# A change to a kernel

A Trainium2 kernel in raw Bass. Each change is traced through the code before it is run; then its result is given, and at the end why.

## The inputs

From the reference program:

~~~python
D_MODEL = 1024
BATCH = 1
SEQ = 1024
DEPTH = 1
DEC_BATCH = 8
DEC_SEQ = 4
PAST_LEN = 4096
PAGE_SIZE = 128
C_CONV = D_MODEL
CONV_WIDTH = 31
N_HEADS = 8
QK_NOPE = 128
QK_ROPE = 64
V_DIM = 128
Q_LORA = 384
KV_LORA = 256
ROPE_THETA = 10000.0
Q_BLOCK = 128
ATTN_SCALE = (QK_NOPE + QK_ROPE) ** -0.5
D_FF = 2816
FFN_CONV_WIDTH = 3
DN_ALPHA = (2.0 * DEPTH) ** 0.25
DN_BETA = (8.0 * DEPTH) ** -0.25
LN_EPS = 1e-5
RMS_EPS = 1e-6
SPLIT_Q = 2 * C_CONV
SPLIT_KV = SPLIT_Q + Q_LORA
SPLIT_KR = SPLIT_KV + KV_LORA
SPLIT_GATE = SPLIT_KR + QK_ROPE
IN_WIDTH = SPLIT_GATE + 2 * D_MODEL
POOL_NUM, POOL_DEN = 5, 4
kernel_name = 'hybrid_conformer_mla_convffn_deepnorm_step'
~~~

The reference program's inputs, by name, type and shape:

~~~text
x_prompt: float32 [1, 1024, 1024]
x_sample: float32 [8, 4, 1024]
cache_kv_latent: float32 [1, 320, 128, 256]
cache_k_rope: float32 [1, 320, 128, 64]
state_conv: float32 [1, 8, 30, 1024]
state_ffn_conv: float32 [1, 8, 2, 5632]
page_table: int32 [8, 32]
w_in: float32 [1, 1024, 4800]
b_in: float32 [1, 4800]
conv_dw_w: float32 [1, 31, 1024]
conv_dw_b: float32 [1, 1024]
conv_ln_g: float32 [1, 1024]
conv_ln_b: float32 [1, 1024]
w_conv_out: float32 [1, 1024, 1024]
q_norm_g: float32 [1, 384]
w_uq: float32 [1, 384, 1536]
kv_norm_g: float32 [1, 256]
w_uk: float32 [1, 256, 8, 128]
w_uv: float32 [1, 256, 8, 128]
w_mla_out: float32 [1, 1024, 1024]
w_mix_out: float32 [1, 1024, 1024]
ln1_g: float32 [1, 1024]
ln1_b: float32 [1, 1024]
w_up: float32 [1, 1024, 5632]
ffn_dw_w: float32 [1, 3, 5632]
ffn_dw_b: float32 [1, 5632]
w_down: float32 [1, 2816, 1024]
ln2_g: float32 [1, 1024]
ln2_b: float32 [1, 1024]
~~~

## The kernel

This version passes the check below. Parts that the changes do not touch are left out, as marked.

~~~python
from contextlib import ExitStack
import numpy as np
import concourse.bass as bass
from concourse import mybir
F32 = mybir.dt.float32
F32R = mybir.dt.float32r
BF16 = mybir.dt.bfloat16
I32 = mybir.dt.int32
ALU = mybir.AluOpType
ACT = mybir.ActivationFunctionType
AX = mybir.AxisListType
P = 128
D = 1024
S = 1024
NB, NT = 8, 4
NS = NB * NT
T = S + NS
CW = 31
FW = 3
H = 8
DN, DR, DV = 128, 64, 128
QL, KL = 384, 256
# ... lines 23 to 25 left out
SCALE = (DN + DR) ** -0.5
# ... lines 27 to 30 left out
C_KR = C_KV + KL
C_G = C_KR + DR
NEG = -1.0e30
MT = D // P
CH = T // 3
# ... lines 36 to 39 left out
V_A, V_GL, V_Q, V_KV, V_KR = 0, 8, 16, 19, 21
V_GA, V_GB, V_CB, V_LG, V_LB, V_QG, V_KG, V_FB = 22, 30, 38, 46, 54, 62, 65, 67
# ... lines 42 to 44 left out
def program(nc, A, O):
    ctx = ExitStack()
    with ctx:
        base0 = (nc.sbuf_base + 63) // 64 * 64
        top = nc.sbuf_usable_end
        def at(name, shape, dt, off):
            size = int(np.prod(shape[1:])) * (2 if dt == BF16 else 4)
            assert base0 + off + size <= top, (name, base0 + off + size, top)
            return nc.alloc_sbuf_tensor_at(name, shape, dt, offset=base0 + off)
        def sem(name):
            return ctx.enter_context(nc.semaphore(name))
        ident = at("ident", [P, P], F32, 0)
# ... lines 57 to 65 left out
        R0 = 4480
# ... lines 67 to 73 left out
        N3 = N2 + 2 * H
# ... lines 75 to 92 left out
        Z = R1 + 4 * XB
# ... lines 94 to 109 left out
        ps6 = ctx.enter_context(nc.psum_tensor("ps6", [P, 6, 512], F32))
        psx = [ps6[:, 0:3, :], ps6[:, 3:6, :]]
        pst = ctx.enter_context(nc.psum_tensor("pst", [P, 2, 512], F32))
        def acc(j):
            return psx[j % 2][:, :, 0:CH]
        def dram(name, shape):
            return nc.dram_tensor(name, shape, F32, kind="Internal").ap()
# ... lines 117 to 127 left out
        X0 = R1
# ... lines 129 to 158 left out
        qsr = at("qsr", [P, H, NS], F32, Z + 26112)
        cnr = at("cnr", [NS, KL], F32, Z + 27136)
        mnew = at("mnew", [H * NT, NB, NS], F32, Z + 28160)
        cnT = at("cnT", [P, 2, NS], F32, Z + 29184)
        krT = at("krT", [P, NS], F32, Z + 29440)
# ... lines 164 to 168 left out
        rinv = at("rinv", [P, 8], F32, Z + 29856)
        HT = H * NT
# ... lines 171 to 179 stand in the diff
        qlr = at("qlr", [P, 2, KL], F32, A0 + 40960)
        selb = at("selb", [P, NB, HT], F32, A0 + 40960)
# ... lines 182 to 188 stand in the diff
        lsg = at("lsg", [P, 2, NB], F32, A0 + 50688)
        ltg = at("ltg", [P, NB], F32, A0 + 50752)
        fac = at("fac", [P, NB], F32, A0 + 50816)
        nmb = at("nmb", [NB, HT], F32, A0 + 50880)
        dfb = at("dfb", [NB, 4, HT], F32, A0 + 51008)
        efb = at("efb", [NB, 4, HT], F32, A0 + 51520)
        tfb = at("tfb", [NB, 4, HT], F32, A0 + 52032)
        lfb = at("lfb", [NB, HT], F32, A0 + 52544)
        rfb = at("rfb", [NB, HT], F32, A0 + 52672)
        ffb = at("ffb", [NB, 4, HT], F32, A0 + 52800)
        qall = at("qall", [P, 3, NB, HT], F32, A0 + 55552)
        pn = at("pn", [NS, HT], F32, Z + 31904)
# ... lines 201 to 206 left out
        wuvp = at("wuvp", [P, 2, H * DV], F32, A0 + 16384)
# ... lines 208 to 335 left out
        qr_t = sem("q_rope_terms")
# ... lines 337 to 351 left out
        wuv_in = sem("w_uv_in")
        c_in_q = [[sem(f"cache{j}_in{g}") for g in range(4)] for j in range(2)]
        k_in = [sem(f"cache_rope_in{g}") for g in range(4)]
        ql_t = sem("w_uk_or_sample_down_parts_in_psum")
        ql_r = sem("w_uk_or_sample_down_parts_read")
        ql_p = sem("q_latent_done")
# ... lines 358 to 365 stand in the diff
        nw_done = sem("new_scores_done")
# ... lines 367 to 373 stand in the diff
        cm_v = sem("combine_steps_vector")
        cm_a = sem("combine_steps_scalar")
# ... lines 376 to 462 left out
        w_in_v = A["w_in"].rearrange("l (k p) c -> p (l k) c", p=P)
        w_co_v = A["w_conv_out"].rearrange("l (k p) c -> p (l k) c", p=P)
        def slot3(t, n):
            return t[:, n % t.shape[1], :].rearrange("p (k c) -> p k c", c=P)
        def split(x):
            return x.rearrange("p (c n) -> p c n", n=CH)
# ... lines 469 to 476 stand in the diff
        CV = count("d p q a b v e f " + " ".join(f"u{k} n{k}" for k in range(MT)))
        CS = count(" ".join(f"sq{m}" for m in range(MT)) + " sd br0 br1 br2 " + " ".join(f"x{k}" for k in range(MT)))
# ... lines 479 to 492 left out
        T_ADD0, T_HI0, T_LO0 = (max(x.values()) for x in (VS, AS, GS))
        RR_IN0, F_IN0 = 16 * MT, [48, 32, 32, 32] + 4 * [8 * MT]
# ... lines 495 to 501 stand in the diff
        BN = {str(t): n for t, n in ((0, 2), (1, 4), (8, 6), (2, 8), (3, 10), (4, 15), (5, 16), (6, 17), (7, 18))}
        PA = count(" ".join(f"c11{t}" for t in range(TH)) + " u23 u20 u43 u21 u40 u22 u41 u42 "
                   + " ".join(f"c12{t}" for t in range(TH)) + " u30 u31 c220 u32 c221 u33 c222 c223 "
                   + " ".join(f"c21{t}" for t in range(TH)))
        p_bank = (pst[:, :, :], ps6[:, 0:2, :], ps6[:, 2:4, :], ps6[:, 4:6, :])
# ... lines 507 to 509 left out
        d_bank = ((ps6[:, 2, :], ps6[:, 3, :], ps6[:, 0, :], ps6[:, 1, :]),
                  (pst[:, 0, :], pst[:, 1, :], ps6[:, 4, :], ps6[:, 5, :]))
        d_tile = lambda e, t: d_bank[e % 2][t]
# ... lines 513 to 523 stand in the diff
        def score_block(i):
            n = (i + 1) * P
# ... lines 526 to 532 left out
        def _(sp):
# ... lines 534 to 536 left out
            for t in range(9):
# ... lines 538 to 543 left out
                if t < 8:
                    sp.dma_start(xrow[t % 4][:, :], A["x_prompt"][0, t * P:(t + 1) * P, :]).then_inc(x_in[t % 4], 16)
                else:
                    sp.dma_start(xrow[0][0:NS, :], A["x_sample"].rearrange("b t c -> (b t) c")).then_inc(x_in[0], 16)
                if t == 0:
                    sp.dma_start(ident[:, :], A["c_ident"]).then_inc(c_in, 16)
            row = lambda v: v.rearrange("l (r p) -> (l r) p", p=P)
            rows = [(0, row(A["b_in"][:, 0:C_KR])), (V_GA, row(A["b_in"][:, C_G:])),
# ... lines 552 to 556 left out
            for c, w, f in kr_parts:
                sp.dma_start(vrow[V_KR:V_KR + 1, c:c + w], A["b_in"][:, C_KR + f:C_KR + f + w]).then_inc(v_in, 16)
# ... lines 559 to 564 left out
            sp.dma_start(maskc[:, :], A["c_mask"]).then_inc(c2_in, 16)
            for t in (2, 3):
                load(t, w_in_v[:, :, gate_cols[t]:gate_cols[t] + P])
            sp.dma_start(wrow[:, :], A["w_mix_out"][0, 0:P, :]).then_inc(wr_in, 16)
# ... lines 569 to 580 left out
            for m in range(1, MT):
# ... lines 582 to 590 left out
                sp.dma_start(wrow[:, :], A["w_mix_out"][0, m * P:(m + 1) * P, :]).then_inc(wr_in, 16)
# ... lines 592 to 765 left out
            def y_store(t):
                n = tile_n(t)
                dst = O["y_p"][0, t * P:(t + 1) * P, :] if t < 8 else O["y_s"].rearrange("b t c -> (b t) c")
# ... lines 769 to 836 left out
        def _(act):
            def hi(n):
                act.wait_ge(raw_in[n % RAW], 16 * (n // RAW + 1))
                act.wait_ge(w_used, n + 1)
                nc.scalar.activation(whi[:, n % HL, :], wraw[:, n % RAW, :], ACT.Copy).then_inc(hi_done, 1)
# ... lines 842 to 876 left out
            for m in range(MT):
                s = m % 2
                past = lambda t: 1 if m >= CSUM and t % 2 == 0 else 0
                for t in range(4):
# ... lines 881 to 901 left out
                    elif t == 1:
                        if m == MT - 2:
                            act.wait_ge(ffn_out, TW_OUT)
                        nc.scalar.activation(split(sg[s][:, :]), acc(1), ACT.Sigmoid,
                                             bias=vec[:, m + V_GL:m + V_GL + 1]).then_inc(free[1], 1)
# ... lines 907 to 953 left out
            def swish(m):
# ... lines 955 to 957 left out
                step(f"x{m}", nc.scalar.activation(tmp[m % 2][:, :], u[:, m, :], ACT.Silu, scale=vec[:, V_LG + m:V_LG + m + 1],
                                                   bias=vec[:, V_LB + m:V_LB + m + 1]))
# ... lines 960 to 1083 left out
            def act_second_rope(h):
                act.wait_ge(proj_done, 2 * h + 1)
                for to, p0, n in ((0, DR, DR), (DR, DR + 32, 32), (DR + 32, DR, 32)):
                    ins = nc.scalar.activation(split(qrb[to:to + n, :]), psx[0][p0:p0 + n, :, 0:CH], ACT.Copy, scale=SCALE)
# ... lines 1088 to 1096 left out
            def act_exp_row(h, i):
# ... lines 1098 to 1100 left out
                nc.scalar.activation(prob_block(i, pbuf[i % 3][:, 0:n]), score_block(i), ACT.Exp, bias=nmx[:, i:i + 1],
                                     accum_out=rs[:, i:i + 1]).then_inc(free[i % 2], 1)
# ... lines 1103 to 1120 left out
            def act_head(h, s, more, i2):
# ... lines 1122 to 1153 left out
                else:
# ... lines 1155 to 1157 left out
                    for r in range(4):
                        act.wait_ge(ql_t, r + 1)
                        nc.scalar.activation(wukT[:, 2 * r:2 * r + 2, :, :].rearrange("p h k n -> p (h k n)"),
                                             psx[r // 2][:, r % 2, :], ACT.Copy).then_inc(ql_r, 1)
                act_out(h, 3)
            act.sem_inc(o_read, 2)
# ... lines 1164 to 1169 left out
            with act.Fori(0, H // 2 - 1) as i:
                for s in range(2):
                    act_head(2 * i + s, s, True, i)
# ... lines 1173 to 1228 stand in the diff
            act.wait_ge(cm_p, 3)
            nc.scalar.activation(olr[:, 0, :], psx[1][:, 0, 0:KL], ACT.Copy).then_inc(cm_a, 1)
            values_hi((MT - 1,), slice(EARLY, S))
            act.wait_ge(cm_p, 4)
            nc.scalar.activation(ol[:, 0, :, :].rearrange("p h (b t) -> p b h t", b=NB),
                                 pst[:, 0, 0:NB * HT].rearrange("p (b h t) -> p b h t", h=H, b=NB), ACT.Copy).then_inc(cm_a, 1)
# ... lines 1235 to 1247 left out
            def said(ins, sem_, name, table):
                told[name] = told.get(name, 0) + 1
                assert len(told) == table[name], name
                ins.then_inc(sem_, 1)
            def step(name, ins):
                said(ins, l1_s, name, AS)
            def square(m):
# ... lines 1255 to 1258 left out
                dst = tmp[m % 2] if m else stat
# ... lines 1260 to 1272 left out
            def biased(c, k, dst):
                return nc.scalar.activation(dst[:, k, part3(c)], res[:, k, part3(c)], ACT.Identity,
                                            bias=vec[:, V_L1B + k:V_L1B + k + 1])
# ... lines 1276 to 1308 left out
            def first_tap(q, v):
                f = q + v * FT
                tap, bias = fwv[:, f:f + 1], vec[:, V_FB + f:V_FB + f + 1]
# ... lines 1312 to 1323 left out
                nc.scalar.activation(hb[v][:, S:].rearrange("p (b t) -> p b t", t=NT), se[v][:, :, 0:NT], ACT.Identity,
                                     bias=bias, scale=tap).then_inc(tap_done, 1)
            def small(q, v):
# ... lines 1327 to 1333 left out
                new = ue[v][:, FW - 1 + S:].rearrange("p (b t) -> p b t", t=NT)
# ... lines 1335 to 1395 left out
            def state_rows_out():
# ... lines 1397 to 1400 left out
                for g, n in ((SG - 2, P), (SG - 1, srows(SG - 1)), (SG, 2 * FT * (FW - 1))):
                    ins = nc.scalar.activation(fout[0:n, g, :], p_rows[0:n, 1, (g - 4) * P:(g - 3) * P], ACT.Copy)
# ... lines 1403 to 1496 left out
        def _(pool):
            pool.sem_inc(lo_done, RAW)
            def lo(n):
                pool.wait_ge(hi_done, n + 1)
                nc.gpsimd.tensor_tensor(wlo[:, n % HL, :], wraw[:, n % RAW, :], whi[:, n % HL, :].bitcast(F32),
                                        ALU.subtract).then_inc(lo_done, 1)
# ... lines 1503 to 1518 left out
            def x_tile(k):
# ... lines 1520 to 1526 left out
                if k:
                    first = tmp[0] if k == 1 else stat
                    nc.gpsimd.tensor_tensor(stat[:, :], first[:, :], tmp[k % 2][:, :], ALU.add).then_inc(x_sum, 1)
# ... lines 1530 to 1585 left out
                                            whi[:, n % HL, 0:w].bitcast(F32), ALU.subtract).then_inc(lo_done, 1 + h % 2)
            kv_rows = A["cache_kv_latent"].rearrange("l g (a r) c -> (l g a) (r c)", r=8)
# ... lines 1588 to 1599 stand in the diff
            pool.wait_ge(idx_done, 4)
            pool.wait_ge(w_used, N2 + HL + 2 * H)
            pool.wait_ge(orow_out[0], 32 * 5)
            pool.wait_ge(orow_out[1], 32 * 4)
            for g in range(4):
                gather_rope(0, g)
# ... lines 1606 to 1609 left out
            gather_latent(0, 3)
            for b in range(1, NB):
# ... lines 1612 to 1626 stand in the diff
                if m == 0:
# ... lines 1628 to 1632 left out
            def low(c):
                for k in (1, 3, 5, 7):
                    if k < 4:
# ... lines 1636 to 1638 left out
                        nc.gpsimd.tensor_scalar(res[:, k, part3(c)], res[:, k, part3(c)], vec[:, V_L1B + k:V_L1B + k + 1],
                                                None, ALU.add).then_inc(l1_g, 1)
# ... lines 1641 to 1698 left out
        def _(dve):
# ... lines 1700 to 1712 left out
            with dve.Fori(0, MT // 2) as i:
                for s in range(2):
# ... lines 1715 to 1735 left out
                    rows = gs_ext[s][:, :, :]
# ... lines 1737 to 1740 left out
                    half = [0, 0]
                    for k_ in range(CW):
                        for x in range(2):
# ... lines 1744 to 1748 left out
                            dst = um[:, x * 512:(x + 1) * 512] if k_ == CW - 1 else pst[:, x, :]
# ... lines 1750 to 1752 left out
                        if k_ == 0:
                            after(k)
                            last = link(nc.vector.reduce_sum(um[:, S:], prod[:, :, :, :].rearrange("p b t k -> p (b t) k"),
                                                             axis=AX.X))
# ... lines 1757 to 1903 left out
            def dve_values(h, r):
                dve.wait_ge(proj_hi, 5 * h + (4 + r))
                rows = slice(2 * r, 2 * r + 2)
# ... lines 1907 to 1955 left out
            dve.sem_inc(pt_lo, 2)
# ... lines 1957 to 1964 left out
            for g in range(4):
                nc.vector.tensor_scalar(idx[:, :, g], ptb[:, :], 16.0, part[:, g:g + 1],
                                        ALU.mult, ALU.add).then_inc(idx_done, 1)
            dve_head(H - 2, 0, True, H // 2 - 1)
            dve_head(H - 1, 1, False, H // 2 - 1)
            dve.wait_ge(pv_done, 4 * H + 1)
# ... lines 1971 to 1979 stand in the diff
            dve.wait_ge(ql_p, 1)
            nc.vector.tensor_copy(qlr[:, 1, :], psx[0][:, 1, 0:KL]).then_inc(ql_c, 1)
# ... lines 1982 to 2047 stand in the diff
            maxes, sums = (pst[0:NB, 0, k * P:(k + 1) * P] for k in range(2))
            nc.vector.tensor_reduce(out=nmb[:, :], in_=maxes.rearrange("b (j q) -> b q j", q=HT), axis=AX.X, op=ALU.min
                                    ).then_inc(cm_v, 1)
            dve.wait_ge(cm_v, 2)
            over_groups = lambda x: x[:, :].unsqueeze(1).to_broadcast([NB, 4, HT])
            nc.vector.tensor_tensor(dfb[:, :, :], over_groups(nmb), maxes.rearrange("b (j q) -> b j q", q=HT), ALU.subtract
                                    ).then_inc(cm_v, 1)
            dve.wait_ge(cm_a, 1)
            nc.vector.tensor_tensor(tfb[:, :, :], efb[:, :, :], sums.rearrange("b (j q) -> b j q", q=HT), ALU.mult
                                    ).then_inc(cm_v, 1)
            dve.wait_ge(cm_v, 4)
            nc.vector.reduce_sum(lfb[:, :], tfb[:, :, :].rearrange("b j q -> b q j"), axis=AX.X).then_inc(cm_v, 1)
# ... lines 2060 to 2077 left out
            nc.vector.tensor_copy(olr[:, 1, :], psx[1][:, 1, 0:KL]).then_inc(cm_v, 1)
            dve.wait_ge(cm_p, 4)
            nc.vector.tensor_copy(ol[:, 1, :, :].rearrange("p h (b t) -> p b h t", b=NB),
                                  pst[:, 1, 0:NB * HT].rearrange("p (b h t) -> p b h t", h=H, b=NB)).then_inc(cm_v, 1)
# ... lines 2082 to 2092 left out
            for m in range(MT):
                dve.wait_ge(w_used, N3 + m + HL + 1)
# ... lines 2095 to 2101 left out
                nc.vector.tensor_tensor(mt[m % 2][:, :], mt[m % 2][:, :], stg[m % 2][:, :], ALU.add).then_inc(mg_done, 1)
# ... lines 2103 to 2107 left out
            def step(name, ins):
                told[name] = 1
                assert len(told) == VS[name], name
                ins.then_inc(l1_v, 1)
# ... lines 2112 to 2245 left out
            def a_sum(x):
# ... lines 2247 to 2249 left out
                if e == 2:
                    dve.wait_ge(dn2_in[k % CR], DN2_IN0[k % CR] + 16 * (k // CR + 1))
                    ins = nc.vector.tensor_tensor(kept, raw, a_raw2(k), ALU.add)
                elif e == 3:
                    dve.wait_ge(ml_done, F_LO0 + x - KH + 1)
                    ins = nc.vector.tensor_tensor(kept, kept, raw, ALU.subtract)
                else:
                    dve.wait_ge(l1_v, SUM0 + x - 3 * KH + 1)
                    ins = nc.vector.tensor_tensor(raw, raw, kept, ALU.subtract)
# ... lines 2259 to 2264 left out
            dve.sem_inc(h_chain, 12)
            dve.sem_inc(f_done, 1)
# ... lines 2267 to 2296 left out
            def step(name, ins):
                said[name] = 1
                assert len(said) == YV[name], name
                ins.then_inc(y_v, 1)
            def add(name, out, a, b):
                added[name] = 1
                assert len(added) == PA[name], name
                nc.vector.tensor_tensor(out, a, b, ALU.add).then_inc(p_add, 1)
# ... lines 2305 to 2325 left out
            def second_row_end(t):
                dve.wait_ge(p_add, PA[f"u3{t}"])
                add(f"c22{t}", acc_c[:, t, :], acc_a[:, t, :], acc_c[:, t, :])
            def second_row(t):
                dve.wait_ge(y_t, 6 * TH + t + 1)
                dve.wait_ge(p_add, PA[f"c22{t}"])
                add(f"c21{t}", acc_a[:, t, :], d_tile(6, t), acc_a[:, t, :])
            def y_part(t, h):
                return halves_of(t)[h] if t < 8 else d_tile(4, h)[0:NS, :]
            def y_out_of(t, h):
                return halves_of(t)[h] if t < 8 else yrow[0:NS, h * NH:(h + 1) * NH]
# ... lines 2337 to 2343 stand in the diff
                    dve.wait_ge(p_add, PA[f"c2{h + 1}{t - TH}"])
                return nc.vector.bn_stats(bst[t][0:n, h, :], y_part(t, h))
# ... lines 2346 to 2351 left out
            def normalise(t):
# ... lines 2353 to 2358 left out
                for h in (1, 0):
                    ins = nc.vector.scalar_tensor_tensor(out=y_out_of(t, h), in0=y_part(t, h), scalar=mv[t][0:n, 0:1],
# ... lines 2361 to 2369 left out
            for x in range(2, NX):
# ... lines 2371 to 2379 left out
                if x == 20:
                    nc.vector.reduce_sum(spick[:, :], ident[:, :].rearrange("p (r q) -> p q r", q=NS), axis=AX.X).then_inc(ql_c, 1)
# ... lines 2382 to 2407 left out
        def _(pe):
# ... lines 2409 to 2725 left out
            pe.sem_inc(t_done, 3)
            pe.sem_inc(pv_done, 1)
# ... lines 2728 to 2740 left out
            pe.wait_ge(ql_r, 4)
# ... lines 2742 to 2744 left out
            for half in range(2):
                for x in range(4):
                    h = 4 * half + x
                    last = nc.tensor.matmul(psx[0][x * NS:(x + 1) * NS, half, 0:KL], qsn[:, h, :],
                                            wukT[:, h, :, :].rearrange("p k n -> p (k n)"), start=True, stop=True)
            last.then_inc(ql_p, 1)
            pe.wait_ge(ql_r, 5)
            pe.wait_ge(ql_c, 3)
            for half in range(2):
# ... lines 2754 to 2865 stand in the diff
                    for w in (whi, wlo):
                        nc.tensor.matmul(psx[0][:, c, 0:CH], slot3(w, N3)[:, k, :], vth[:, k, part3(c)],
                                         start=k == 0 and w is whi, stop=False)
            def mla_lo(cs_, ks):
                for k in ks:
                    pe.wait_ge(vl_done, max(MT // 2 + 1 if 2 in cs_ else 0, k + (1 if k < MT // 2 else 2)))
                    for c in cs_:
                        last = nc.tensor.matmul(psx[0][:, c, 0:CH], slot3(whi, N3)[:, k, :], vtl[:, k, part3(c)],
                                                start=False, stop=k == KT - 1)
                return last
            pe.wait_ge(lo_done, N3 + RAW + 1)
            mla_hi(0, range(KT))
            prob_turn(NB - 1, psx[1])
# ... lines 2879 to 2885 stand in the diff
            pe.wait_ge(cm_v, 9)
            pe.wait_ge(or_done, NB)
            for half in range(2):
                for x in range(4):
                    b = 4 * half + x
                    last = nc.tensor.matmul(psx[1][x * HT:(x + 1) * HT, half, 0:KL], selb[:, b, :], orw[:, b, :],
# ... lines 2892 to 2901 left out
            pe.wait_ge(wuv_in, 16)
# ... lines 2903 to 2925 left out
            def step(name, ins):
                told[name] = 1
                assert len(told) == PS[name], name
                ins.then_inc(l1_p, 1)
# ... lines 2930 to 3157 left out
    new = np.full((NS, NB, H, NT), NEG, np.float32)
# ... lines 3159 to 3165 left out
def kernel(**inputs):
# ... lines 3167 to 3169 left out
    arrays, ins, outs = {}, {}, {}
# ... lines 3171 to 3175 left out
        ins[name] = nc.dram_tensor(f"in_{name}", a.shape, mybir.dt.from_np(a.dtype), kind="ExternalInput").ap()
    for name, shape in _OUTS:
        outs[name] = nc.dram_tensor(f"out_{name}", shape, F32, kind="ExternalOutput").ap()
# ... lines 3179 to 3181 left out
~~~

## The check

Each version is built for the chip and then run in the instruction-level simulator with its race detector on. The run must end, and the outputs must be finite and agree with the reference within bounds. A version can fail by a data race, a semaphore race, a deadlock, NaN or inf, wrong values, a read of memory that it has not written, or a refusal by the build. The simulator fills memory that was never written with NaN and refuses most reads of bytes that still belong to an earlier tile.

## Change 1, to the kernel above

~~~diff
--- before.py
+++ after.py
@@ -171,9 +171,11 @@
         NTL = PAST // P
         cb = [at(f"cb{j}", [P, NTL, KL], F32, X0 + j * 32768) for j in range(2)]
         A0 = U0 + XB
-        ctb = [at(f"ct{g}", [P, 2, 512], F32, (R0 + 8192 + g * 4096, R0 + 16384 + g * 4096, A0 - 16384 + g * 4096)[g // 2 if g < 4 else 2])
-               for g in range(8)]
-        kt = [at(f"kt{p}", [P, 2, 2, P], F32, A0 + 16384 + p * 2048) for p in range(4)]
+        QD, LB, RB = 32, KL // 32, DR // 32
+        ctb = [at(f"ct{g}", [P, LB, NTL // 4, QD], F32, (R0 + 8192, R0 + 24576, A0, A0 + 8192)[g]) for g in range(4)]
+        ctr = at("ctr", [P, RB, NTL, QD], F32, A0 + 16384)
+        qrl = [at(f"qrl{x}", [P, NB, LB // 2, HT], F32, (R0 + 20480, R0 + 36864)[x]) for x in range(2)]
+        qrr = at("qrr", [P, NB, RB, HT], F32, X0 + 65536)
         kb = at("kb", [P, NTL, DR], F32, A0 + 32768)
         orw = at("orw", [P, NB, KL], F32, A0 + 24576)
         px = at("px", [P, 8, P], F32, A0 + 40960)
@@ -182,7 +184,6 @@
         olr = at("olr", [P, 2, KL], F32, A0 + 41984)
         vsr = at("vsr", [P, 2, DV], F32, A0 + 40960)
         ex = at("ex", [P, 2 * 512 + NS], F32, A0 + 45056)
-        qc = [at(f"qc{j}", [P, 4, HT], F32, A0 + 49408 + j * 512) for j in range(2)]
         sn = at("sn", [P, NS], F32, A0 + 50432)
         mxc = at("mxc", [P, 2], F32, A0 + 50560)
         nmg = at("nmg", [P, NB], F32, A0 + 50624)
@@ -358,8 +359,6 @@
         ql_c = sem("q_latent_read")
         qc_done = sem("sample_queries_set")
         ct_done = sem("cache_transposed")
-        ct_a = sem("cache_copied_by_scalar")
-        ct_v = sem("cache_copied_by_vector")
         sc_done = sem("sample_scores_done")
         mf_done = sem("sample_max_done")
         ex_done = sem("sample_exp_done")
@@ -367,7 +366,6 @@
         nw_read = sem("new_scores_read")
         spt_done = sem("sample_prob_transposed")
         spt_a = sem("sample_prob_copied_by_scalar")
-        spt_v = sem("sample_prob_copied_by_vector")
         spv_done = sem("sample_pv_steps")
         or_done = sem("sample_out_copied")
         cm_p = sem("combine_steps_tensor")
@@ -469,8 +467,6 @@
         gate_cols = (0, D, C_G + D, C_G)
         PVB = (0, 1, 1, 0)
         kr_parts = ((0, 64, 0), (64, 32, 32), (96, 32, 0))
-        def place(j, u):
-            return psx[(j + u) % 2]
         def count(names):
             return {name: k + 1 for k, name in enumerate(names.split())}
         STEPS = 5 + 2 * CW + 3
@@ -495,7 +491,7 @@
         S3_0, SUM0, RS0, RD0 = T_ADD0 + 8, T_ADD0 + 8 + KH, T_HI0 + 8, T_LO0 + 4
         RS = {n: RS0 + j + 1 for j, n in enumerate(("11", "22", "samples", "12", "21"))}
         TW_IN, TW_C, TW_OUT = 32 * KH, 4 * KH, 16 * KH
-        UP_V0, UP_A0, F_HI0, F_LO0, SP_T0, SP_C0 = MT, MT, 2 * MT + 1, MT, 4, 6
+        UP_V0, UP_A0, F_HI0, F_LO0, SP_T0, SP_C0 = MT, MT, 2 * MT + 1, MT, 4, 11
         part3 = lambda c: slice(c * CH, (c + 1) * CH)
         Y_TURN = (0, 1, 8, 2, 3, 4, 5, 6, 7)
         YV = count(" ".join(f"s{t} a{t} r{t} b{t}0 b{t}1" for t in Y_TURN))
@@ -513,11 +509,16 @@
         d_parts = lambda e: d_bank[(e + 1) % 2][TH - 1]
         halves_of = lambda t: ((acc_b[:, t, :], acc_d[:, t, :]) if t < TH else
                                (acc_a[:, t - TH, :], acc_c[:, t - TH, :]))
-        TURN = [g + (g >= 4) for g in range(8)]
-        A_CHUNK, A_PAIR, A_ALL = (1, 3, 4, 5, 6, 8, 9, 11), {0: 2, 2: 7, 3: 10}, 11
-        V_CHUNK, V_PAIR, V_ALL = (1, 2, 3, 5, 6, 7, 8, 9), {1: 4}, 9
+        S4 = ps6[:, 1:5, 0:NTL // 4 * QD]
+        Q_SETS = 7
         W = psx[1][:, 2, :]
         EARLY = 2 * CH
+        def set_in_psum(x):
+            return (ps6[:, 2 + x // 2, x % 2 * 256:(x % 2 + 1) * 256] if x < LB else ps6[:, 0, (x - LB) * 256:(x - LB + 1) * 256]
+                    ).rearrange("p (h b t) -> p b h t", h=H, b=NB)
+        def query_set(x):
+            return (qrl[x // (LB // 2)][:, :, x % (LB // 2), :] if x < LB else qrr[:, :, x - LB, :]
+                    ).rearrange("p b (h t) -> p b h t", h=H)
         def key_parts(i):
             n = (i + 1) * P
             return [(0, n)] if n <= 512 else [(0, n // 2), (n // 2, n)] if i == 4 else [(0, 512), (512, n)]
@@ -1173,56 +1174,47 @@
             act_head(H - 2, 0, True, H // 2 - 1)
             act_head(H - 1, 1, False, H // 2 - 1)
             act.wait_ge(pv_done, 4 * H + 1)
-            def chunk_a(b, j, g):
-                act.wait_ge(ct_done, 8 * b + (g + 1))
-                nc.scalar.activation(ctb[g][:, 0, :], place(j, TURN[g])[:, 0, :], ACT.Copy).then_inc(ct_a, 1)
-                if g // 2 in A_PAIR and g % 2 == 0:
-                    nc.scalar.activation(kt[g // 2][:, :, :, :].rearrange("p c w n -> p (c w n)"), psx[0][:, 2, :], ACT.Copy
-                                         ).then_inc(ct_a, 1)
             def act_exp(b):
                 act.wait_ge(mf_done, 3 * b + 3)
+                if b:
+                    act.wait_ge(spt_done, b)
+                by_slot = lambda x: x.rearrange("p (t i k) -> p i t k", i=4, k=QD)
+                nc.scalar.activation(by_slot(ex[:, 0:1024]), S4.rearrange("p i (t k) -> p i t k", k=QD), ACT.Exp,
+                                     bias=nmg[:, b:b + 1], accum_out=lsg[:, 0, b:b + 1])
+                nc.scalar.activation(ex[:, 1024:], sn[:, :], ACT.Exp, bias=nmg[:, b:b + 1],
+                                     accum_out=lsg[:, 1, b:b + 1]).then_inc(ex_done, 1)
+            def prob_copies(b, turned):
                 act.wait_ge(spt_done, b + 1)
-                nc.scalar.activation(ex[:, 0:1024], pst[:, :, :].rearrange("p r n -> p (r n)"), ACT.Exp,
-                                     bias=nmg[:, bass.ds(b, 1)],
-                                     accum_out=lsg[:, 0, bass.ds(b, 1)])
-                nc.scalar.activation(ex[:, 1024:], sn[:, :], ACT.Exp, bias=nmg[:, bass.ds(b, 1)],
-                                     accum_out=lsg[:, 1, bass.ds(b, 1)]).then_inc(ex_done, 1)
-            def prob_a(b, turned):
-                act.wait_ge(spt_done, b + 2)
-                nc.scalar.activation(px[:, 0:4, :].rearrange("p t q -> p (t q)"), turned[:, 0, :], ACT.Copy
-                                     ).then_inc(spt_a, 1)
+                if b:
+                    act.wait_ge(spv_done, b)
+                for x in range(2):
+                    ins = nc.scalar.activation(px[:, 4 * x:4 * x + 4, :].rearrange("p t q -> p (t q)"), turned[:, x, :], ACT.Copy)
+                    if x == 0:
+                        ins.then_inc(spt_a, 1)
+                nc.scalar.activation(pn[:, :], W[0:NS, 288:288 + HT], ACT.Copy).then_inc(spt_a, 1)
             def values_hi(ks, cols):
                 for k in ks:
                     nc.scalar.activation(vth[:, k, cols], vt[:, k, cols], ACT.Copy).then_inc(vh_done, 1)
-            def act_sample(b, j, first=False, last=False):
-                chunk_a(b, j, 0)
-                chunk_a(b, j, 1)
-                if not first:
-                    act_exp(b - 1)
-                chunk_a(b, j, 2)
-                chunk_a(b, j, 3)
-                if not first:
-                    prob_a(b - 1, place(j, 4))
-                for g in range(4, 8):
-                    chunk_a(b, j, g)
-                    if last and g in (4, 7):
-                        act.wait_ge(spv_done, 2 * (NB - 1))
-                        values_hi(range(g - 4, g) if g == 4 else range(4, MT), slice(0, EARLY))
             act.wait_ge(ql_p, 1)
             nc.scalar.activation(qlr[:, 0, :], psx[0][:, 0, 0:KL], ACT.Copy).then_inc(ql_r, 1)
             act.wait_ge(ql_p, 2)
             nc.scalar.activation(qall[:, 1, :, :].rearrange("p b (h t) -> p b h t", h=H),
                                  pst[:, 1, 0:H * NS].rearrange("p (h b t) -> p b h t", h=H, b=NB), ACT.Copy).then_inc(ql_r, 1)
-            act_sample(0, 0, True)
-            hi(N3)
-            hi(N3 + 1)
-            with act.Fori(0, NB // 2 - 1) as i:
-                act_sample(2 * i + 1, 1)
-                act_sample(2 * i + 2, 0)
-            act_sample(NB - 1, 1, last=True)
-            act_exp(NB - 1)
-            act.dma_start(wuvp[:, :, :], A["w_uv"][0].rearrange("(k p) h n -> p k (h n)", p=P)).then_inc(wuv_in, 16)
-            prob_a(NB - 1, psx[1])
+            act.wait_ge(ql_p, 3)
+            for x in range(LB // 2):
+                nc.scalar.activation(query_set(x), set_in_psum(x), ACT.Copy).then_inc(ql_r, 1)
+            nc.scalar.activation(query_set(LB), set_in_psum(LB), ACT.Copy).then_inc(ql_r, 1)
+            for b in range(NB):
+                act_exp(b)
+                if b == NB - 1:
+                    act.dma_start(wuvp[:, :, :], A["w_uv"][0].rearrange("(k p) h n -> p k (h n)", p=P)).then_inc(wuv_in, 16)
+                    hi(N3 + 1)
+                prob_copies(b, pst if b < NB - 1 else psx[1])
+                if b == 0:
+                    hi(N3)
+                if b == NB - 2:
+                    act.wait_ge(spv_done, NB - 1)
+                    values_hi(range(MT), slice(0, EARLY))
             act.wait_ge(cm_v, 3)
             nc.scalar.activation(efb[:, :, :], dfb[:, :, :], ACT.Exp).then_inc(cm_a, 1)
             values_hi(range(MT - 1), slice(EARLY, S))
@@ -1588,12 +1580,12 @@
             kr_rows = A["cache_k_rope"].rearrange("l g (a r) c -> (l g a) (r c)", r=8)
             def gather_rope(b, g):
                 if b:
-                    pool.wait_ge(ct_done, 8 * (b - 1) + 2 * g + 1)
+                    pool.wait_ge(ct_done, 5 * (b - 1) + 1)
                 pool.indirect_dma_start(kb[:, 8 * g:8 * g + 8, :].rearrange("p t c -> p (t c)"), None, kr_rows,
                                         bass.IndirectOffsetOnAxis(ap=idx[:, b, g:g + 1], axis=0)).then_inc(k_in[g], 16)
             def gather_latent(b, g):
                 if b >= 2:
-                    pool.wait_ge(spv_done, 2 * (b - 2) + 1 + g // 2)
+                    pool.wait_ge(spv_done, b - 1)
                 pool.indirect_dma_start(cb[b % 2][:, 8 * g:8 * g + 8, :].rearrange("p t c -> p (t c)"), None, kv_rows,
                                         bass.IndirectOffsetOnAxis(ap=idx[:, b, g:g + 1], axis=0)
                                         ).then_inc(c_in_q[b % 2][g], 16)
@@ -1612,15 +1604,14 @@
                 if b == 1:
                     for g in range(4):
                         gather_latent(b, g)
-                for g in range(3):
+                for g in range(4):
                     gather_rope(b, g)
                 if b > 1:
                     for g in range(4):
                         gather_latent(b, g)
-                gather_rope(b, 3)
                 if b == 2:
                     lo(N3)
-                    lo(N3 + 1)
+            lo(N3 + 1)
             for n in range(N3 + 2, N5 + 2):
                 lo(n)
                 m = n - N4 - 1
@@ -1971,9 +1962,6 @@
             hbt = lambda x: x.rearrange("p (h b t) -> p b h t", h=H, b=NB)
             nc.vector.tensor_copy(qall[:, 2, :, :].rearrange("p b (h t) -> p b h t", h=H),
                                   hbt(qsr[:, :, :].rearrange("p h n -> p (h n)"))).then_inc(ql_c, 1)
-            for j in range(2):
-                nc.vector.memset(qc[j][DR:P, 2, :], 0.0).then_inc(qc_done, 1)
-                nc.vector.memset(qc[j][0:DR, 3, :], 0.0).then_inc(qc_done, 1)
             nc.vector.memset(krT[DR:P, :], 0.0).then_inc(qc_done, 1)
             nc.vector.memset(sn[:, :], NEG).then_inc(qc_done, 1)
             nc.vector.reduce_sum(sel[:, :], ident[:, :].rearrange("p (r q) -> p q r", q=HT), axis=AX.X).then_inc(ql_c, 1)
@@ -1982,66 +1970,44 @@
             dve.wait_ge(ql_p, 2)
             nc.vector.tensor_copy(qall[:, 0, :, :].rearrange("p b (h t) -> p b h t", h=H),
                                   hbt(pst[:, 0, 0:H * NS])).then_inc(ql_c, 1)
-            def queries(b, j):
-                at_b = lambda x: x.rearrange("p o n -> p (o n)")
-                nc.vector.tensor_copy(qc[j][:, 0:2, :], qall[:, 0:2, bass.ds(b, 1), :].rearrange("p k o n -> p k (o n)")
-                                      ).then_inc(qc_done, 1)
-                nc.vector.tensor_copy(qc[j][0:DR, 2, :], at_b(qall[0:DR, 2, bass.ds(b, 1), :])).then_inc(qc_done, 1)
-                nc.vector.tensor_copy(qc[j][DR:P, 3, :], at_b(qall[DR:P, 2, bass.ds(b, 1), :])).then_inc(qc_done, 1)
-            def chunk_v(b, j, g):
-                dve.wait_ge(ct_done, 8 * b + (g + 1))
-                nc.vector.tensor_copy(ctb[g][:, 1, :], place(j, TURN[g])[:, 1, :]).then_inc(ct_v, 1)
-                if g // 2 in V_PAIR and g % 2 == 0:
-                    nc.vector.tensor_copy(kt[g // 2][:, :, :, :].rearrange("p c w n -> p (c w n)"), psx[0][:, 2, :]
-                                          ).then_inc(ct_v, 1)
-            def new_scores(b, first):
+            def turn_rope(b):
+                if b:
+                    dve.wait_ge(sc_done, b)
+                for g in range(4):
+                    dve.wait_ge(k_in[g], 16 * (b + 1))
+                nc.vector.transpose(ctr[:, :, :, :], kb[:, :, :].rearrange("p t (j k) -> p j t k", k=QD)).then_inc(ct_done, 1)
+            def turn_latent(b, g):
+                dve.wait_ge(c_in_q[b % 2][g], 16 * (b // 2 + 1))
+                nc.vector.transpose(ctb[g][:, :, :, :], cb[b % 2][:, 8 * g:8 * g + 8, :].rearrange("p t (j k) -> p j t k", k=QD)
+                                    ).then_inc(ct_done, 1)
+            def new_scores(b):
                 dve.wait_ge(nw_done, b + 1)
-                if not first:
+                if b:
                     dve.wait_ge(ex_done, b)
-                nc.vector.tensor_tensor(sn[0:HT, :], W[0:HT, 256:256 + NS],
-                                        mnew[:, bass.ds(b, 1), :].rearrange("p o n -> p (o n)"), ALU.add).then_inc(nw_read, 1)
+                nc.vector.tensor_tensor(sn[0:HT, :], W[0:HT, 256:256 + NS], mnew[:, b, :], ALU.add).then_inc(nw_read, 1)
                 dve.wait_ge(nw_read, b + 1)
                 nc.vector.reduce_max(mxc[:, 1:2], sn[:, :], axis=AX.X).then_inc(mf_done, 1)
             def group_max(b):
-                dve.wait_ge(sc_done, 2 * b + 2)
-                nc.vector.reduce_max(mxc[:, 0:1], pst[:, :, :].rearrange("p r n -> p (r n)"), axis=AX.X).then_inc(mf_done, 1)
+                dve.wait_ge(sc_done, b + 1)
+                nc.vector.reduce_max(mxc[:, 0:1], S4, axis=AX.XY).then_inc(mf_done, 1)
                 dve.wait_ge(mf_done, 3 * b + 2)
-                nc.vector.reduce_max(nmg[:, bass.ds(b, 1)], mxc[:, :], axis=AX.X, negate=True).then_inc(mf_done, 1)
-            def prob_v(b, turned):
-                dve.wait_ge(spt_done, b + 2)
-                nc.vector.tensor_copy(px[:, 4:8, :].rearrange("p t q -> p (t q)"), turned[:, 1, :])
-                nc.vector.tensor_copy(pn[:, :], W[0:NS, 288:288 + HT]).then_inc(spt_v, 1)
+                nc.vector.reduce_max(nmg[:, b:b + 1], mxc[:, :], axis=AX.X, negate=True).then_inc(mf_done, 1)
             def out_copy(b):
-                dve.wait_ge(spv_done, 2 * b + 2)
-                nc.vector.tensor_copy(orw[:, bass.ds(b, 1), :].rearrange("p o n -> p (o n)"), W[:, 0:KL]).then_inc(or_done, 1)
-            def dve_sample(b, j, first=False, last=False):
-                chunk_v(b, j, 0)
-                if not first:
-                    group_max(b - 1)
-                for g in range(1, 4):
-                    chunk_v(b, j, g)
-                if not first:
-                    prob_v(b - 1, place(j, 4))
-                chunk_v(b, j, 4)
-                if not first:
+                dve.wait_ge(spv_done, b + 1)
+                nc.vector.tensor_copy(orw[:, b, :], W[:, 0:KL]).then_inc(or_done, 1)
+            dve.wait_ge(ql_p, 3)
+            for x in range(LB // 2, LB):
+                nc.vector.tensor_copy(query_set(x), set_in_psum(x)).then_inc(qc_done, 1)
+            nc.vector.tensor_copy(query_set(LB + 1), set_in_psum(LB + 1)).then_inc(qc_done, 1)
+            for b in range(NB):
+                turn_rope(b)
+                for g in range(3):
+                    turn_latent(b, g)
+                new_scores(b)
+                if b:
                     out_copy(b - 1)
-                chunk_v(b, j, 5)
-                chunk_v(b, j, 6)
-                new_scores(b, first)
-                chunk_v(b, j, 7)
-                if not last:
-                    queries(b + 1, 1 - j)
-            dve.wait_ge(ql_c, 4)
-            dve.wait_ge(ql_r, 6)
-            dve.wait_ge(qc_done, 6)
-            queries(0, 0)
-            dve_sample(0, 0, first=True)
-            with dve.Fori(0, NB // 2 - 1) as i:
-                dve_sample(2 * i + 1, 1)
-                dve_sample(2 * i + 2, 0)
-            dve_sample(NB - 1, 1, last=True)
-            group_max(NB - 1)
-            prob_v(NB - 1, psx[1])
+                turn_latent(b, 3)
+                group_max(b)
             dve.wait_ge(ex_done, NB)
             nc.vector.tensor_tensor(ltg[:, :], lsg[:, 0, :], lsg[:, 1, :], ALU.add).then_inc(cm_v, 1)
             dve.wait_ge(cm_p, 1)
@@ -2337,7 +2303,7 @@
             def half_stats(t, h):
                 n = tile_n(t)
                 if t == 8:
-                    dve.wait_ge(ql_p, 2 + h + 1)
+                    dve.wait_ge(ql_p, 3 + h + 1)
                 elif t < TH:
                     dve.wait_ge(p_add, PA[f"c1{h + 1}{t}"])
                 else:
@@ -2754,112 +2720,70 @@
                 for k in range(2):
                     last = nc.tensor.transpose(pst[:, k, half * P:(half + 1) * P], qlr[:, half, k * P:(k + 1) * P], ident[:, :])
             last.then_inc(ql_p, 1)
+            for x in range(LB):
+                for half in range(2):
+                    c = x % 2 * 256 + half * P
+                    for i in range(4):
+                        nc.tensor.matmul(ps6[i * QD:(i + 1) * QD, 2 + x // 2, c:c + P], qlr[:, half, x * QD:(x + 1) * QD],
+                                         ident[:, :], start=True, stop=True)
+            pe.wait_ge(qr_t, 3 * H)
+            for x in range(RB):
+                for i in range(4):
+                    last = nc.tensor.matmul(ps6[i * QD:(i + 1) * QD, 0, x * 256:(x + 1) * 256], ident[:, x * QD:(x + 1) * QD],
+                                            qsr[:, :, :].rearrange("p h n -> p (h n)"), start=True, stop=True)
+            last.then_inc(ql_p, 1)
             pe.wait_ge(ql_c, 4)
-            pe.wait_ge(ql_r, 6)
-            def head(b, j, first):
-                if not first:
-                    pe.wait_ge(or_done, b)
+            pe.wait_ge(ql_r, 11)
+            pe.wait_ge(qc_done, Q_SETS)
+            def head(b):
+                if b:
+                    pe.wait_ge(nw_read, b)
                 dst = W[0:HT, 256:256 + NS]
                 for k in range(2):
-                    nc.tensor.matmul(dst, qc[j][:, k, :], cnT[:, k, :], start=k == 0, stop=False)
-                nc.tensor.matmul(dst, qc[j][:, 2, :], krT[:, :], start=False, stop=True).then_inc(nw_done, 1)
-            def turn(b, j, g, first, half):
-                if g % 2 == 0:
-                    pe.wait_ge(c_in_q[j][g // 2], 16 * half + 16)
-                    pe.wait_ge(k_in[g // 2], 16 * b + 16)
-                if g == 5:
-                    if not first:
-                        pe.wait_ge(spt_a, b)
-                        pe.wait_ge(spt_v, b)
-                elif g >= 2:
-                    before = {2: 0, 3: 1, 4: 3, 6: 4, 7: 5}[g]
-                    pe.wait_ge(ct_a, A_ALL * b + A_CHUNK[before])
-                    pe.wait_ge(ct_v, V_ALL * b + V_CHUNK[before])
-                elif not first:
-                    pe.wait_ge(ct_a, A_ALL * b + (A_CHUNK[6 + g] - A_ALL))
-                    pe.wait_ge(ct_v, V_ALL * b + (V_CHUNK[6 + g] - V_ALL))
-                dst = place(j, TURN[g])
-                for v in range(4):
-                    for k in range(2):
-                        last = nc.tensor.transpose(dst[:, k, v * P:(v + 1) * P], cb[j][:, 4 * g + v, k * P:(k + 1) * P],
-                                                   ident[:, :])
-                if g % 2 == 0:
-                    pair = g // 2
-                    if pair == 2:
-                        pe.wait_ge(ct_v, V_ALL * b + V_PAIR[1])
-                    elif pair:
-                        pe.wait_ge(ct_a, A_ALL * b + A_PAIR[pair - 1])
-                    elif not first:
-                        pe.wait_ge(ct_a, A_ALL * b + (A_PAIR[3] - A_ALL))
-                    for v in range(4):
-                        t = 8 * pair + 2 * v
-                        last = nc.tensor.transpose(psx[0][:, 2, v * P:(v + 1) * P],
-                                                   kb[:, t:t + 2, :].rearrange("p t c -> p (t c)"), ident[:, :])
-                last.then_inc(ct_done, 1)
-            def scores(b, j, r, first=False):
-                if r == 0:
-                    pe.wait_ge(ct_a, A_ALL * b + A_CHUNK[3])
-                    pe.wait_ge(ct_v, V_ALL * b + V_CHUNK[3])
-                    pe.wait_ge(qc_done, 3 * b + 9)
-                    if not first:
-                        pe.wait_ge(ex_done, b)
-                else:
-                    pe.wait_ge(ct_a, A_ALL * b + A_ALL)
-                    pe.wait_ge(ct_v, V_ALL * b + V_ALL)
-                for step in range(4):
-                    for x in range(4):
-                        g = 4 * r + x
-                        out = pst[x * HT:(x + 1) * HT, r, :]
-                        if step < 2:
-                            nc.tensor.matmul(out, qc[j][:, step, :], ctb[g][:, step, :], start=step == 0, stop=False)
-                        else:
-                            out = out.rearrange("q (w e n) -> q e w n", w=2, e=2)[:, step - 2, :, :]
-                            last = nc.tensor.matmul(out, qc[j][:, step, :], kt[g // 2][:, g % 2, :, :], start=False,
-                                                    stop=step == 3)
+                    nc.tensor.matmul(dst, qall[:, k, b, :], cnT[:, k, :], start=k == 0, stop=False)
+                nc.tensor.matmul(dst, qall[:, 2, b, :], krT[:, :], start=False, stop=True).then_inc(nw_done, 1)
+            def scores(b):
+                for step, x in enumerate((*range(LB, LB + RB), *range(LB))):
+                    if step == 0:
+                        pe.wait_ge(ct_done, 5 * b + 1)
+                    if step == RB:
+                        pe.wait_ge(ct_done, 5 * b + 5)
+                    for g in range(4):
+                        for i in range(4):
+                            rows = slice(i * QD, (i + 1) * QD)
+                            if x < LB:
+                                w, keys = qrl[x // (LB // 2)][rows, b, x % (LB // 2), :], ctb[g][rows, x, :, :]
+                            else:
+                                w, keys = qrr[rows, b, x - LB, :], ctr[rows, x - LB, 8 * g:8 * g + 8, :]
+                            last = nc.tensor.matmul(S4[g * HT:(g + 1) * HT, i, :], w, keys.rearrange("p t k -> p (t k)"),
+                                                    start=step == 0, stop=step == LB + RB - 1)
                 last.then_inc(sc_done, 1)
             def prob_turn(b, turned):
                 pe.wait_ge(ex_done, b + 1)
+                if b:
+                    pe.wait_ge(spt_a, 2 * b)
                 for t in range(8):
                     nc.tensor.transpose(turned[:, t // 4, (t % 4) * P:(t % 4 + 1) * P], ex[:, t * P:(t + 1) * P],
                                         ident[:, :])
                 nc.tensor.transpose(W[0:NS, 288:288 + P], ex[:, 1024:], ident[:, :]).then_inc(spt_done, 1)
-            def values(b, j):
-                pe.wait_ge(spt_a, b + 1)
-                pe.wait_ge(spt_v, b + 1)
+            def values(b):
+                pe.wait_ge(spt_a, 2 * b + 1)
+                if b:
+                    pe.wait_ge(or_done, b)
                 for t in range(8):
-                    for x in range(4):
-                        last = nc.tensor.matmul(W[x * HT:(x + 1) * HT, 0:KL], px[:, t, x * HT:(x + 1) * HT],
-                                                cb[j][:, 16 * (t // 4) + 4 * x + t % 4, :], start=t == 0,
-                                                stop=t == 7 and x > 0)
-                    if t == 3:
-                        last.then_inc(spv_done, 1)
+                    if t == 4:
+                        pe.wait_ge(spt_a, 2 * b + 2)
+                    for g in range(4):
+                        nc.tensor.matmul(W[g * HT:(g + 1) * HT, 0:KL], px[:, t, g * HT:(g + 1) * HT], cb[b % 2][:, 8 * g + t, :],
+                                         start=t == 0, stop=t == 7 and g > 0)
                 nc.tensor.matmul(W[0:HT, 0:KL], pn[:, :], cnr[:, :], start=False, stop=True).then_inc(spv_done, 1)
-            def pe_sample(b, j, half, first=False):
-                turn(b, j, 0, first, half)
-                if not first:
-                    scores(b - 1, 1 - j, 1)
-                turn(b, j, 1, first, half)
-                turn(b, j, 2, first, half)
-                turn(b, j, 3, first, half)
-                if not first:
-                    pe.wait_ge(ct_a, A_ALL * b + A_CHUNK[2])
-                    pe.wait_ge(ct_v, V_ALL * b + V_CHUNK[2])
-                    prob_turn(b - 1, place(j, 4))
-                turn(b, j, 4, first, half)
-                if not first:
-                    values(b - 1, 1 - j)
-                scores(b, j, 0, first)
-                turn(b, j, 5, first, half)
-                turn(b, j, 6, first, half)
-                head(b, j, first)
-                turn(b, j, 7, first, half)
-            pe.sem_inc(spt_done, 1)
-            pe_sample(0, 0, 0, first=True)
-            for i in range(0, NB // 2 - 1):
-                pe_sample(2 * i + 1, 1, i)
-                pe_sample(2 * i + 2, 0, i + 1)
-            pe_sample(NB - 1, 1, NB // 2 - 1)
-            scores(NB - 1, 1, 1)
+            for b in range(NB):
+                if b:
+                    prob_turn(b - 1, pst)
+                head(b)
+                if b:
+                    values(b - 1)
+                scores(b)
             def mla_hi(c, ks):
                 for k in ks:
                     pe.wait_ge(vh_done, 2 * MT + 1 if c == 2 else k + 1)
@@ -2879,7 +2803,7 @@
             pe.wait_ge(cm_v, 1)
             nc.tensor.transpose(pst[0:NB, 0, 0:P], nmg[:, :], ident[:, :])
             nc.tensor.transpose(pst[0:NB, 0, P:2 * P], ltg[:, :], ident[:, :]).then_inc(cm_p, 1)
-            values(NB - 1, 1)
+            values(NB - 1)
             pe.wait_ge(cm_v, 7)
             nc.tensor.transpose(pst[:, 1, 0:NB], ffb[:, :, :].rearrange("b j q -> b (j q)"), ident[0:NB, 0:NB]).then_inc(cm_p, 1)
             mla_hi(1, range(0, 3))
~~~

### Trace

**Step 1. Hunks in order.**
- Buffers: `ctb` becomes four [P,8,8,32] tiles (8192 B each), and `ctr` [P,2,32,32] sits at A0+16384. `qrl` is two 4096 B tiles at R0+20480 and R0+36864; `qrr` is 2048 B at X0+65536. `kt` and `qc` go.
- Semaphores `ct_a`, `ct_v`, `spt_v` and `place` go; `SP_C0` goes from 6 to 11.
- `S4` = ps6 banks 1..4, `Q_SETS` = 7, and helpers `set_in_psum` and `query_set` arrive.
- ACT: unrolled sample loop, `prob_copies` now also copying `pn`, query-set copies, `hi(N3)` and `hi(N3+1)` moved.
- Pool: waits on `ct_done` and `spv_done` rescaled, `lo(N3+1)` moved.
- DVE: 32x32 transposes replace PSUM copies of turned tiles; query-set copies added.
- `half_stats` waits `ql_p` one higher.
- PE: query replication, row-tiled `scores`, a new order of `prob_turn`, `head`, `values`.

**Step 2. Space and aliasing.** `ctb` takes A0..A0+16384, `ctr` runs to A0+24576, where `orw` starts; `orw` ends at A0+32768, where `kb` starts. `cb` ends at X0+65536, where `qrr` starts. Whether `qrr` ends by Z depends on XB, which is left out. `wuvp` covers exactly `ctr`. Its DMA follows `act_exp(7)`, which waits `mf_done` 24. `group_max(7)` waits `sc_done` 8, so the last `ctr` read is done. The slot bases behind `qrl` are left out; the delayed `hi(N3+1)` and `lo(N3+1)` both fall after that same `mf_done` wait, which fits a sharing of slot 3.

**Step 3. Setup counts.** `ql_r`: 4 from wukT, 5 for qlr, 6 for qall, four latent sets and one rope set give 11, matching `pe.wait_ge(ql_r, 11)`. `qc_done`: krT and sn memsets 2, four latent sets, one rope set, 7 = `Q_SETS`. `ql_c`: qall, sel, qlr, qall give 4. `ql_p` reaches 3, and `half_stats` is shifted by one. The increments of `qr_t` are left out. The qsr bytes themselves are covered anyway: `ql_c` 3 comes after the DVE copy out of `qsr`.

**Step 4. Does the 32x32 layout compute the right scores?** The Trainium skill's VectorE page says the transpose works on 32x32 blocks, so `ctr[32i+k, j, t, r]` holds `kb[32i+r, t, 32j+k]`. The replicated queries hold element 32x+k on row 32i+k for each i. `S4[g*32+q, i, t*32+r]` then sums ten K=32 products: two rope, eight latent. `by_slot` writes `ex` column t*128+i*32+k, which is partition 32i+k of tile 8g+t. `values` pairs `px[:, t, g*HT:...]` with `cb[..., 8*g+t, :]`. The values agree. Row tile i always writes bank 1+i, so two row tiles never share a bank, and each group is one quadrant of one bank.

**Step 5. Loop order and deadlock.** For b=0: rope turn, `ct_done` 1, latent turns to 5, interleaved with `head(0)`, `nw_done` 1, `nw_read` 1. `scores(0)` waits 5 and gives `sc_done` 1. `mf_done` 3, `ex_done` 1. For b=1, PE runs `prob_turn(0)`, then `head(1)` on `nw_read` 1, then `values(0)` on `spt_a` 1 and 2, giving `spv_done` 1, then `scores(1)`. DVE's `out_copy(0)` needs `spv_done` 1, which precedes `scores(1)`; its fourth latent turn follows. For b=7, `values(6)` needs `or_done` 6, given at b=6. After the loop `prob_turn(7, psx[1])` needs `spt_a` 14, from b=0..6, and `values(7)` needs `or_done` 7, given inside b=7. No cycle appears in the printed lines.

**Step 6. Byte reuse in SBUF.** `ctb` and `ctr` are rewritten after `sc_done` b in `turn_rope`. `kb` is regathered after `ct_done` 5(b-1)+1. `cb` for b=2 waits `spv_done` 1; `values(0)` is behind `scores(0)`, which waited for the latent turns. `px` and `pn` are rewritten after `spv_done` b. `ex` waits `spt_done` b. `sn` waits `ex_done` b. All close.

**Step 7. Query copies out of bank 0.** `set_in_psum(8)` is `ps6[:, 0, 0:256]`, read by ACT; `set_in_psum(9)` is `ps6[:, 0, 256:512]`, read by DVE. Both engines start on `ql_p` 3 and each makes four latent copies first. Latent sets 0..3 are banks 2 and 3 (ACT), 4..7 banks 4 and 5 (DVE). Only the fifth copy meets in bank 0, all four quadrants. Is there an order between the two? ACT waits only `ql_p` 3, DVE only `ql_p` 3; neither waits for the other's `ql_r` or `qc_done`. The Trainium skill's PSUM page states that a ScalarE read and a VectorE read of one bank and quadrant raise the collision error even at disjoint columns. This is an unordered conflict.

**Step 8. Bank 5, `W`.** Three regions share it: values 0:256, new scores 256:288, turned new probabilities 288:416. Take b=1. `prob_turn(0)` ends with the transpose into `W[0:NS, 288:416]` and `spt_done` 1. ACT then makes two `px` copies and reads `W[0:NS, 288:320]` into `pn`, giving `spt_a` 2. PE meanwhile goes to `head(1)`, whose only wait is `nw_read` 1, already met, and writes `W[0:32, 256:288]`: same bank, quadrant 0. Then `values(0)` starts at `spt_a` 1, which the first `px` copy alone satisfies, and writes `W[g*32.., 0:256]` for t=0..3. The wait for `spt_a` 2 stands only at `t == 4`. So PE writes bank 5 quadrant 0 with nothing ordering it against ACT's `pn` read.

DVE is in the same bank: `new_scores(1)` reads `W[0:32, 256:288]` on `nw_done` 2, while PE has moved on to `values(0)`, which never waits for `nw_read` 2.

The removed lines had ordered these: `values` waited `spt_v` b+1, after the `pn` copy, and `head` waited `or_done` b and came after `values` and `scores`. Bytes stay disjoint, but the PSUM page's rule is by bank and quadrant, not by address.

**Step 9. Other PSUM places.** S4: `group_max` then `act_exp` on `mf_done`; `scores(b)` follows `prob_turn(b-1)`, which waits `ex_done` b, so banks 1..4 are ordered. `pst`: `prob_turn(b)` waits `spt_a` 2b. `prob_turn(7, psx[1])` reuses banks 3 and 4 after `ex_done` 8. `out_copy(b-1)` is finished before `group_max(b)`, hence before `prob_turn(b)`. These hold.

**Step 10. Weighing.** Arithmetic, counts and byte reuse hold up. Step 7 comes first in time, as two reads in bank 0. Step 8 recurs each sample, as PE writes beside ACT and DVE reads in bank 5 quadrant 0. Waits keep the bytes apart but not the bank. The forecast is a PSUM bank conflict, reported as a data race. The remaining doubts are left-out waits on `qr_t`, `sc_done` or `spv_done`, and whether disjoint columns of one bank are reported.

Verdict before the run: it fails with a data race (chance of passing: 27 in 100).

### Result

The version failed with a data race.

~~~text
PsumBankConflict: PSUM bank conflict (core 0): Activation READ(ps6) and the earlier DVE READ(ps6) both use PSUM bank 0, partitions 0-31, and nothing orders them: the earlier instruction is DVE instruction #979 and engine Activation is only synchronized with DVE instructions through #973.
Prior Instruction I-7169 : DVE TensorCopy out=[dt.float32@qrr_151_set+32:[[512, 128], [64, 8], [1, 32]]] in=[dt.float32@ps6_set+256:[[3072, 128], [4, 8], [32, 8], [1, 4]]]  update:S[sample_queries_set]++1
Current Instruction I-2573 : ACT Activation out=[dt.float32@qrr_151_set:[[512, 128], [64, 8], [1, 32]]] in=[dt.float32@ps6_set:[[3072, 128], [4, 8], [32, 8], [1, 4]], 0, 1, 0] func=ActivationFunctionType.Copy  update:S[w_uk_or_sample_down_parts_read]++1
~~~

## Trying a fix

Step 7: the message pairs ACT's copy of query set `LB` with DVE #979, set `LB + 1`, in bank 0; ACT knows DVE only through #973. One reader must wait. Step 8 names the same slip in bank 5, so `head` and `values` must wait for both readers.

~~~diff
--- before.py
+++ after.py
@@ -1999,4 +1999,5 @@
             for x in range(LB // 2, LB):
                 nc.vector.tensor_copy(query_set(x), set_in_psum(x)).then_inc(qc_done, 1)
+            dve.wait_ge(ql_r, 11)
             nc.vector.tensor_copy(query_set(LB + 1), set_in_psum(LB + 1)).then_inc(qc_done, 1)
             for b in range(NB):
@@ -2739,4 +2740,5 @@
                 if b:
                     pe.wait_ge(nw_read, b)
+                    pe.wait_ge(spt_a, 2 * b)
                 dst = W[0:HT, 256:256 + NS]
                 for k in range(2):
@@ -2768,10 +2770,8 @@
                 nc.tensor.transpose(W[0:NS, 288:288 + P], ex[:, 1024:], ident[:, :]).then_inc(spt_done, 1)
             def values(b):
-                pe.wait_ge(spt_a, 2 * b + 1)
+                pe.wait_ge(spt_a, 2 * b + 2)
                 if b:
                     pe.wait_ge(or_done, b)
                 for t in range(8):
-                    if t == 4:
-                        pe.wait_ge(spt_a, 2 * b + 2)
                     for g in range(4):
                         nc.tensor.matmul(W[g * HT:(g + 1) * HT, 0:KL], px[:, t, g * HT:(g + 1) * HT], cb[b % 2][:, 8 * g + t, :],
@@ -2783,4 +2783,5 @@
                 head(b)
                 if b:
+                    pe.wait_ge(nw_read, b + 1)
                     values(b - 1)
                 scores(b)
~~~

`ql_r` 11 counts ACT's bank 0 read. `head(b)` now follows the `pn` read, `values(b - 1)` follows `new_scores(b)`, and `values(NB - 1)` follows `spt_a` 16. DVE reaches `nw_read` b + 1 on `nw_done` and `ex_done` already given, and its gathers need only `spv_done` b - 1, so no cycle appears. The remaining risk is a hidden fault in left-out aliases or waits; a pass is likelier than not. Chance of passing: 73 in 100.

The patched version passed the check.

The run confirms that no bank conflict or deadlock is left in the simulator; the patched version was not run on a chip. This is a cure: both banks get real orders. `values` gives up starting after the first `px` copy, and its overlap with `new_scores(b)`. The bank 5 hunks were not tested alone. The forecast's "its gathers need only `spv_done` b - 1" is false: `gather_rope` waits for `ct_done` 5(b - 1) + 1. The other gather, `gather_latent`, fits it.

## Why change 1 failed

The rule is the PSUM page's: two engines on one bank and quadrant need an order, reads and disjoint columns included. Before the change ACT and DVE copied the queries from different banks of `pst`, and DVE alone made both reads of the small regions of `W`, with `spt_v`, `or_done` and, for the new scores, the wait for `ex_done` in `prob_turn` among the waits that held PE back.

On a chip an overlap would harm: that page measured ScalarE-read with VectorE-read raising the error, mostly with wrong data. The failing version was not run there.

The trace in hindsight. Step 7 decided it, with the exact pair of copies that the message reports.

Step 8's second fault, in bank 5, was reported by no run, since the first one stopped the check. The printed waits support it, and the patched version orders that bank too: `head` waits for `spt_a` 2b, and `values` for `spt_a` 2b + 2 and, inside the loop, for `nw_read` of the new sample. No run shows whether the check would have reported it.

The result settles step 10's doubt whether disjoint columns of one bank are reported. Step 2 on slot sharing and the end of `qrr`, and step 3 on `qr_t`, rested on left-out lines; the pass shows no fault there.

To carry over. When a change splits PSUM copies between ScalarE and VectorE behind one shared wait, list the bank and quadrant of each engine's every copy. Two reads of one bank and quadrant by two engines, even at disjoint columns, still need an order.
